# A change to a kernel

A Trainium2 kernel in Tile. Each change is traced through the code before it is run; then its result is given, and at the end why.

## The inputs

From the reference program:

~~~python
D_MODEL = 1024
BATCH = 1
SEQ = 1024
DEPTH = 2
HEAD_DIM = 64
N_HEADS = 4
GROUP_W = N_HEADS * HEAD_DIM
N_GROUPS = 4
D_MIX = N_GROUPS * GROUP_W
ROPE_THETA = 10000.0
ATT_BLOCK = 128
NEG = -1e30
LN_EPS = 1e-5
A_KV_HEADS = 2
A_WINDOW = 128
B_CONV = 4
B_CHUNK = 128
B_FBIAS_LO = 3.0
B_FBIAS_HI = 6.0
C_CHUNK = 64
C_EPS = 1e-6
CMP_LEN = 32
CMP_STRIDE = 16
SLC_LEN = 64
N_SEL = 8
NSA_WINDOW = 512
SLC_QBLOCK = 32
FORCE_SCORE = 1e6
DN_ALPHA = (2.0 * DEPTH) ** 0.25
DN_BETA = (8.0 * DEPTH) ** -0.25
SPLITS = (
    ('a_q', GROUP_W), ('a_k', A_KV_HEADS * HEAD_DIM), ('a_v', A_KV_HEADS * HEAD_DIM), ('a_z', GROUP_W),
    ('b_qk', 2 * GROUP_W), ('b_v', GROUP_W), ('b_if', 2 * N_HEADS), ('b_o', GROUP_W), ('b_z', GROUP_W),
    ('c_q', GROUP_W), ('c_f', GROUP_W), ('c_i', GROUP_W), ('c_z', GROUP_W),
    ('d_q', GROUP_W), ('d_kv', 6 * HEAD_DIM), ('d_g', 3 * N_HEADS), ('d_z', GROUP_W),
)
N_COLS = sum(size for _, size in SPLITS)
def setup_inputs(seed: int = 0) -> dict:
    key = jax.random.key(seed)
    ks = jax.random.split(key, 17)
    f32 = jnp.float32
    nrm = lambda k, shape, s: s * jax.random.normal(k, shape, f32)
    x = jax.random.normal(ks[0], (BATCH, SEQ, D_MODEL), f32)
    ln0_g = 1.0 + nrm(ks[1], (D_MODEL,), 0.02)
    ln0_b = nrm(ks[2], (D_MODEL,), 0.02)
    w_in = nrm(ks[3], (DEPTH, D_MODEL, N_COLS), D_MODEL ** -0.5)
    off_f = _col_offset('b_if') + N_HEADS
    b_in = nrm(ks[4], (DEPTH, N_COLS), 0.02)
    b_in = b_in.at[:, off_f:off_f + N_HEADS].add(jnp.linspace(B_FBIAS_LO, B_FBIAS_HI, N_HEADS, dtype=f32))
    a_sinks = nrm(ks[5], (DEPTH, N_HEADS), 0.5)
    b_conv_w = nrm(ks[6], (DEPTH, B_CONV, 2 * GROUP_W), B_CONV ** -0.5)
    b_conv_b = nrm(ks[7], (DEPTH, 2 * GROUP_W), 0.02)
    c_lb = nrm(ks[8], (DEPTH, GROUP_W), 0.5)
    c_norm_g = 1.0 + nrm(ks[9], (DEPTH, GROUP_W), 0.02)
    d_cmp_pe = nrm(ks[10], (DEPTH, 2, CMP_LEN, HEAD_DIM), 0.02)
    d_cmp_w1 = nrm(ks[11], (DEPTH, 2, CMP_LEN * HEAD_DIM, HEAD_DIM), (CMP_LEN * HEAD_DIM) ** -0.5)
    d_cmp_w2 = nrm(ks[12], (DEPTH, 2, HEAD_DIM, HEAD_DIM), HEAD_DIM ** -0.5)
    w_out = nrm(ks[13], (DEPTH, D_MIX, D_MODEL), DN_BETA * D_MIX ** -0.5)
    ln_g = 1.0 + nrm(ks[14], (DEPTH, D_MODEL), 0.02)
    ln_b = nrm(ks[15], (DEPTH, D_MODEL), 0.02)
    return {'x': x, 'ln0_g': ln0_g, 'ln0_b': ln0_b, 'w_in': w_in, 'b_in': b_in, 'a_sinks': a_sinks,
            'b_conv_w': b_conv_w, 'b_conv_b': b_conv_b, 'c_lb': c_lb, 'c_norm_g': c_norm_g,
            'd_cmp_pe': d_cmp_pe, 'd_cmp_w1': d_cmp_w1, 'd_cmp_w2': d_cmp_w2, 'w_out': w_out,
            'ln_g': ln_g, 'ln_b': ln_b}
def setup_inputs(seed=0):
    import zlib
    import numpy as np
    out = dict(_drawn_inputs(seed))
    spreads = {}
    factors = {'a_sinks': 8.0,
     'b_conv_b': 8.0,
     'c_lb': 6.222,
     'c_norm_g': 8.0,
     'd_cmp_pe': 8.0,
     'd_cmp_w1': 3.998}
    for name, (base, spread) in spreads.items():
        noise = np.random.default_rng([zlib.crc32(name.encode()), seed]).standard_normal(out[name].shape)
        drawn = base * np.exp(spread * noise) if base else spread * noise
        out[name] = jnp.asarray(drawn.astype(out[name].dtype))
    for name, factor in factors.items():
        out[name] = (out[name] * factor).astype(out[name].dtype)
    return out
~~~

## The kernel

This version passes the check below. Parts that the changes do not touch are left out, as marked.

~~~python
import math
from contextlib import ExitStack
import numpy as np
import concourse.bass as bass
import concourse.tile as tile
from concourse import mybir
from concourse._compat import with_exitstack
F32 = mybir.dt.float32
F32R = mybir.dt.float32r
BF16 = mybir.dt.bfloat16
I8 = mybir.dt.int8
AF = mybir.ActivationFunctionType
OP = mybir.AluOpType
AX = mybir.AxisListType
PSUM = bass.MemoryType.PSUM
T, D, DEPTH = 1024, 1024, 2
# ... lines 17 to 23 stand in the diff
LN_EPS = 1e-5
C_EPS = 1e-6
ALPHA = (2.0 * DEPTH) ** 0.25
# ... lines 27 to 76 left out
def consts():
# ... lines 78 to 97 left out
    cur = t // 64
    forced = (j == 0) | (j == cur) | (j == cur - 1)
    keep = np.where(forced | (j > cur), 0.0, 1.0)
    add = np.where(j > cur, NEG, np.where(forced, 1e6, 0.0))
# ... lines 102 to 110 left out
    sel = np.zeros((128, 4, 128), np.float32)
# ... lines 112 to 115 left out
def bc(ap, n, axis):
    dims = [list(x) for x in ap.ap]
    dims.insert(1 + axis, [0, n])
    return bass.AP(tensor=ap.tensor, offset=ap.offset, ap=dims)
# ... lines 120 to 122 left out
def tile_hybrid(ctx, tc, I, out, dbg=None, depth=DEPTH):
    nc = tc.nc
    V, S, G, PE, SY = nc.vector, nc.scalar, nc.gpsimd, nc.tensor, nc.sync
    def f(ap):
        return ap.bitcast(F32)
    const = ctx.enter_context(tc.tile_pool(name="const", bufs=1))
    fix = ctx.enter_context(tc.tile_pool(name="fix", bufs=1))
    wp = ctx.enter_context(tc.tile_pool(name="wp", bufs=2))
    sm = ctx.enter_context(tc.tile_pool(name="sm", bufs=1))
    mp = ctx.enter_context(tc.tile_pool(name="mp", bufs=1))
    pj = ctx.enter_context(tc.tile_pool(name="pj", bufs=2, space=PSUM))
    psS = ctx.enter_context(tc.tile_pool(name="psS", bufs=3, space=PSUM))
# ... lines 135 to 149 stand in the diff
        st = sm.tile([128, 2, 6], F32, tag="st", name="st", bufs=2)
        for j in range(2):
            V.bn_stats(out=st[:, j, :], in_=x_t[:, j * 512:(j + 1) * 512])
        mv = sm.tile([128, 2], F32, tag="mv", name="mv", bufs=2)
        V.bn_aggr(out=mv, in_=st)
        ve = sm.tile([128, 4], F32, tag="ve", name="ve", bufs=2)
        V.tensor_scalar(ve[:, 0:1], mv[:, 1:2], LN_EPS, None, op0=OP.add)
        S.activation(out=ve[:, 1:2], in_=ve[:, 0:1], func=AF.Ln)
        S.activation(out=ve[:, 2:3], in_=ve[:, 1:2], func=AF.Exp, scale=-0.5)
        V.tensor_tensor(ve[:, 1:2], ve[:, 2:3], ve[:, 2:3], op=OP.mult)
        V.tensor_tensor(ve[:, 1:2], ve[:, 1:2], ve[:, 0:1], op=OP.mult)
        V.tensor_scalar(ve[:, 1:2], ve[:, 1:2], -0.5, 1.5, op0=OP.mult, op1=OP.add)
        V.tensor_tensor(ve[:, 3:4], ve[:, 1:2], ve[:, 2:3], op=OP.mult)
        V.scalar_tensor_tensor(x_t, x_t, mv[:, 0:1], gb[0], op0=OP.subtract, op1=OP.mult)
        V.scalar_tensor_tensor(x_t, x_t, ve[:, 3:4], gb[1], op0=OP.mult, op1=OP.add)
    def load_gb(g, b, tag=None):
        if tag is not None:
            gb2 = mp.tile([128, 2, D], F32, tag=tag, name="gb2")
            gb = [gb2[:, 0, :], gb2[:, 1, :]]
        else:
            gb = [mp.tile([128, D], F32, tag="P", name="gb", bufs=PB) for _ in range(2)]
# ... lines 171 to 200 stand in the diff
            ps = pj.tile([128, 512], F32, tag="pj", name="ps_t")
            for i in range(4):
                PE.transpose(ps[:, i * 128:(i + 1) * 128], h_t[:, (4 * j + i) * 128:(4 * j + i + 1) * 128], ident)
# ... lines 204 to 207 left out
            V.tensor_tensor(lo, p3, f(hi), op=OP.subtract)
    def load_piece(src, n):
        w = wp.tile([128, 2, 2, 276], F32R, tag="W", name="w_split", bufs=WB)
        wr = wp.tile([128, 2, 276], F32, tag="wraw", name="w_raw", bufs=2)
        hi, lo, w3 = w[:, 0, :, :n], w[:, 1, :, :n], wr[:, :, :n]
        SY.dma_start(w3, src.rearrange("p (k n) -> p k n", k=2))
        S.copy(out=hi, in_=w3)
        G.tensor_tensor(lo, w3, f(hi), op=OP.subtract)
        return hi, lo
    def load_in(l, ch):
# ... lines 218 to 229 stand in the diff
                b = hT['lo'][:, k, t * 128:(t + 1) * 128]
                hi, lo = W[k // 2][0][:, k % 2, :], W[k // 2][1][:, k % 2, :]
                PE.matmul(ps[:, :n], a, hi, start=(k == 0), stop=False)
                PE.matmul(ps[:, :n], a, lo, start=False, stop=False)
                PE.matmul(ps[:, :n], b, hi, start=False, stop=(k == 7))
            evac(t, ps[:, :n], bias)
    def proj_feat(l, ch, evac):
        n = len(CHUNKS[ch])
        W = load_in(l, ch)
        for m in range(n // 128):
            ps = pj.tile([128, 512], F32, tag="pj", name="ps_f")
            for k in range(8):
                a = W[k // 2][0][:, k % 2, m * 128:(m + 1) * 128]
                b = W[k // 2][1][:, k % 2, m * 128:(m + 1) * 128]
# ... lines 244 to 248 left out
            evac(m, ps)
    def sigmoid_to(e, src, nb):
        S.activation(out=e, in_=src, func=AF.Exp, scale=-1.0, bias=nb)
        V.tensor_scalar(e, e, BIG, None, op0=OP.min)
        S.activation(out=e, in_=e, func=AF.Ln, bias=1.0)
        S.activation(out=e, in_=e, func=AF.Exp, scale=-1.0)
    def rope(dst, src, H, ctab, stab, P=128):
        t1 = sm.tile([128, 4, 64], F32, tag="rp1", name="rp1")[:P, :H]
        t2 = sm.tile([128, 4, 64], F32, tag="rp2", name="rp2")[:P, :H]
        G.tensor_tensor(t1.rearrange("p h (z d) -> p (h z) d", z=2), src.rearrange("p h (z d) -> p (h z) d", z=2),
                        bc(ctab, 2 * H, 0), op=OP.mult)
        sb = bc(stab, H, 0)
        G.tensor_tensor(t2[:, :, 0:32], src[:, :, 32:64], sb, op=OP.mult)
        G.tensor_tensor(t2[:, :, 32:64], src[:, :, 0:32], sb, op=OP.mult)
        G.tensor_tensor(dst[:, :, 0:32], t1[:, :, 0:32], t2[:, :, 0:32], op=OP.subtract)
        G.tensor_tensor(dst[:, :, 32:64], t1[:, :, 32:64], t2[:, :, 32:64], op=OP.add)
    def stack_k(src, dst, P, w, extra=None):
        H = src.shape[1]
        ps = psT.tile([64, 4, 128], F32, tag="T", name="ps_k")
        for h in range(H):
            PE.transpose(ps[:, h, :P], src[:, h, :], ident[:P, :P])
        S.copy(out=dst[0:64], in_=ps[:, :H, :w])
        if extra is not None:
            S.copy(out=extra, in_=ps[:, 0, :w])
        V.tensor_tensor(dst[64:128], ps[:, :H, :w], f(dst[0:64]), op=OP.subtract)
    def stack_q(q_t):
        ps = psT.tile([64, 512], F32, tag="T", name="ps_q")
        for h in range(NH):
            PE.transpose(ps[:, h * 128:(h + 1) * 128], q_t[:, 64 * h:64 * h + 64], ident)
        A1 = mp.tile([128, 4, 128], F32R, tag="A1", name="A1", bufs=AB)
        A2 = mp.tile([80, 4, 128], F32R, tag="A2", name="A2", bufs=AB)
        a1 = A1.rearrange("p a b -> p (a b)")
        S.activation(out=a1[0:64], in_=ps, func=AF.Copy, scale=HD ** -0.5)
        V.tensor_scalar(a1[64:128], ps, HD ** -0.5, None, op0=OP.mult)
        V.scalar_tensor_tensor(A2[0:64].rearrange("p a b -> p (a b)"), ps, HD ** -0.5, f(a1[0:64]),
                               op0=OP.mult, op1=OP.subtract)
        return A1, A2
    def scores(i, k0, A1, A2, kcols, Kblk, weigh, win, sink=None):
        nk = i + 1 - k0
        n0 = nk if nk <= 4 else (nk + 1) // 2
        cuts = [(0, n0 * 128)] + ([(n0 * 128, nk * 128)] if n0 < nk else [])
        lo_mask = win and (i - k0) * 128 == win
        stt = sm.tile([128, 4, 2, 4], F32, tag="stt", name="stt", bufs=3)
        P = []
        for c, (a, b) in enumerate(cuts):
            n = b - a
            hb = 4 if n <= 128 else 2 if n <= 256 else 1
            Pc = [mp.tile([128, 2, 512], F32, tag="P", name="P", bufs=PB) for _ in range(2)]
            P.append(Pc)
            for h0 in range(0, NH, hb):
                Sp = psS.tile([128, 512], F32, tag="S", name="S_ps")[:, :hb * n].rearrange("p (h k) -> p h k", h=hb)
# ... lines 300 to 338 left out
        for c, (a, b) in enumerate(cuts):
            for h in SCALE_ORDER:
                p_ = P[c][h // 2][:, h % 2, :b - a]
# ... lines 342 to 346 left out
    def values(sc, Vt, O, first, last):
        k0, cuts, P = sc
        nk = cuts[-1][1] // 128
        for c, (a, b) in enumerate(cuts):
            for kb in range(a // 128, b // 128):
                ps = psT.tile([128, 4, 128], F32, tag="T", name="ps_pt")
                for h in range(NH):
                    PE.transpose(ps[:, h, :], P[c][h // 2][:, h % 2, kb * 128 - a:kb * 128 - a + 128], ident)
                PT = mp.tile([128, 4, 128], F32, tag="PT", name="PT", bufs=PTB)
# ... lines 356 to 363 left out
    lay, hd = {}, {}
    def groups(stage):
        l, hf = stage // 2, stage % 2
        T0 = NTH * hf
# ... lines 368 to 372 left out
        fb = lay['fb']
        gi = sm.tile([128, NTH, 20], F32, tag="gi", name="gi")
        def pb(ch, m):
            j = FB[ch] + m
            return fb[:, 0, j:j + 1], fb[:, 1, j:j + 1]
        def new_y():
            return mp.tile([128, 2, 2, TH], F32R, tag="Y", name="Y")
        def y_split(Y, t, yf):
            y3 = yf.rearrange("p (a b) -> p a b", a=2)
            hi = Y[:, 0, :, t * 128:(t + 1) * 128]
            S.copy(out=hi, in_=y3)
            G.tensor_tensor(Y[:, 1, :, t * 128:(t + 1) * 128], y3, f(hi), op=OP.subtract)
        def out_proj(grp, Y, first):
            W = [load_piece(I['w_out'][l, grp, j], 256) for j in range(4)]
            for t in range(NTH):
                for c2 in range(2):
                    ps = pj.tile([128, 512], F32, tag="pj", name="ps_o")
                    for j in range(2):
                        hi, lo = W[2 * c2 + j]
                        o_ = ps[:, j * 256:(j + 1) * 256]
                        for k in range(2):
                            a = Y[:, 0, k, t * 128:(t + 1) * 128]
                            b = Y[:, 1, k, t * 128:(t + 1) * 128]
                            PE.matmul(o_, a, hi[:, k, :], start=(k == 0 and j == 0), stop=False)
                            PE.matmul(o_, a, lo[:, k, :], start=False, stop=False)
                            PE.matmul(o_, b, hi[:, k, :], start=False, stop=(k == 1 and j == 1))
                    a_ = acc[:, t, c2 * 512:(c2 + 1) * 512]
                    if first:
                        V.scalar_tensor_tensor(a_, a_, ALPHA, ps, op0=OP.mult, op1=OP.add)
                    else:
                        V.tensor_tensor(a_, a_, ps, op=OP.add)
            if dbg is not None and l == 0:
                yb = mp.tile([128, 2, TH], F32, tag="P", name="dbg_y", bufs=PB)
                V.tensor_tensor(yb, f(Y[:, 0]), f(Y[:, 1]), op=OP.add)
                SY.dma_start(dbg[hf, :, 2 * grp:2 * grp + 2, :], yb)
        def proj_silu(ch, Z, scale=None):
            def ev(m, ps):
# ... lines 410 to 412 left out
                if scale is not None:
                    V.tensor_scalar(z, z, scale(m), None, op0=OP.mult)
                V.scalar_tensor_tensor(z, ps, b, z, op0=OP.add, op1=OP.mult)
            proj_feat(l, ch, ev)
        def new_z(nm):
            return mp.tile([128, 2, TH], F32, tag="Z", name=nm)
        def ev_q(dst):
            def ev(t, ps, bias):
                qt = sm.tile([128, 4, 64], F32, tag="qt", name="qt")
                V.tensor_tensor(qt, ps.rearrange("p (h d) -> p h d", h=4), bias[:, :256].rearrange("p (h d) -> p h d", h=4),
                                op=OP.add)
                rope(dst[:, t, :].rearrange("p (h d) -> p h d", h=4), qt, 4, cos[:, T0 + t, :], sin[:, T0 + t, :])
            return ev
        def ev_kv(dst, Vt, extra=None, rest=None, T1=T0):
            def ev(t, ps, bias):
                kt = sm.tile([128, 2, 64], F32, tag="qt", name="kt")
                V.tensor_tensor(kt.rearrange("p a b -> p (a b)"), ps[:, 0:128], bias[:, 0:128], op=OP.add)
                V.tensor_tensor(Vt[:, T1 + t].rearrange("p a b -> p (a b)"), ps[:, 128:256], bias[:, 128:256], op=OP.add)
                if rest is not None:
                    V.tensor_tensor(rest[:, t, :], ps[:, 256:276], bias[:, 256:276], op=OP.add)
                kr = sm.tile([128, 2, 64], F32, tag="kr", name="kr")
                rope(kr, kt, 2, cos[:, T0 + t, :], sin[:, T0 + t, :])
                c_ = slice((T1 + t) * 128, (T1 + t + 1) * 128)
                stack_k(kr, dst[:, 0:2, c_], 128, 128, extra=None if extra is None else extra[0:64, c_])
            return ev
        def group_D():
# ... lines 439 to 448 stand in the diff
                    h_t = mp.tile([128, D], F32, tag="P", name="h_t", bufs=PB)
                    SY.dma_start(h_t, I['x'][(T0 + t) * 128:(T0 + t + 1) * 128, :] if l == 0 else hd[hf][t])
                if l == 0:
                    norm(h_t, gb)
                    if hf == 1:
                        SY.dma_start(hd[1][t], h_t)
                to_feature(h_t, t)
            if hf == 0:
                lay['Vd'] = mp.tile([128, NT, 2, 64], F32, tag="Vd", name="Vd")
                lay['KD'] = mp.tile([128, 3, T], F32R, tag="KD", name="KD")
                G.dma_start(lay['KD'][64:80, 2, :], I['onehot'])
                lay['vc'] = sm.tile([64, 64], F32, tag="vc", name="vc")
                G.memset(lay['vc'], 0.0)
# ... lines 462 to 474 stand in the diff
            if hf == 1:
                for z, rows in enumerate(kv_rows):
                    G.tensor_copy(XT[rows, z, 0:16], xtail[rows])
            def ev_dx(m, ps):
                b, nb = pb('dx', 0)
                for z, rows in enumerate(kv_rows):
                    S.activation(out=XT[rows, z, 16:528], in_=ps[rows], func=AF.Identity, bias=b[rows])
                    if hf == 0:
                        G.tensor_copy(xtail[rows], XT[rows, z, 512:528])
# ... lines 484 to 487 left out
            w1 = [mp.tile([128, 16, 64], F32, tag="P", name="w1", bufs=PB) for _ in range(2)]
# ... lines 489 to 493 left out
            Hps = psO.tile([128, 256], F32, tag="O", name="Hps")
# ... lines 495 to 498 left out
            hb = sm.tile([128, 1], F32, tag="hb", name="hb")
# ... lines 500 to 502 left out
            hs = sm.tile([128, 32], F32, tag="hs", name="hs")
            sigmoid_to(hs, hx, 0.0)
            V.tensor_tensor(hx, hx, hs, op=OP.mult)
            c_ps = [psS.tile([32, 64], F32, tag="S", name="c_ps") for _ in range(2)]
            for z in range(2):
                PE.matmul(c_ps[z][0:nb_, :], hx[64 * z:64 * z + 64, 0:nb_], w2[64 * z:64 * z + 64, :], start=True, stop=True)
            V.tensor_copy(vc[32 * hf:32 * hf + nb_, :], c_ps[1][0:nb_, :])
            kc = sm.tile([32, 2, 64], F32, tag="Ad", name="kc")
            G.memset(kc, 0.0)
# ... lines 512 to 519 stand in the diff
            yield 'mix'
            if stage > 0:
                for t in range(NTH):
                    SY.dma_start(acc[:, t, :], hd[hf][t])
            def front(t):
                i = T0 + t
                A1, A2 = stack_q(qd[:, t, :])
                Sc = psS.tile([128, 512], F32, tag="S", name="Sc")
                Sc3 = Sc[:, :4 * nc_].rearrange("p (h n) -> p h n", h=4)
# ... lines 529 to 535 left out
                P3 = Pc[:, :, :nc_]
# ... lines 537 to 544 left out
                if hf == 1:
# ... lines 546 to 553 left out
                    V.tensor_tensor(im[:, 0, :], im[:, 0, :], impk[:, t, 0, :], op=OP.mult)
                    V.tensor_tensor(im[:, 0, :], im[:, 0, :], impk[:, t, 1, :], op=OP.add)
                    V.max(out=im[:, 1, 0:8], in_=im[:, 0, :])
                    V.match_replace(out=im[:, 2, :], in_to_replace=im[:, 1, 0:8], in_values=im[:, 0, :], imm_value=-3e38)
                    V.tensor_tensor(im[:, 3, :], im[:, 0, :], im[:, 2, :], op=OP.is_equal)
                    V.tensor_scalar(im[:, 3, :], im[:, 3, :], NEG, None, op0=OP.mult)
                V.tensor_tensor(P3, P3, gs[:, t, :, 0:1].to_broadcast([128, 4, nc_]), op=OP.mult)
                k0 = max(0, i - 4)
                win = scores(i, k0, A1, A2, lambda h, a, b: KD[:, 1, 128 * k0 + a:128 * k0 + b], None,
                             gs[:, t, :, 2], 512)
                return A1, A2, Pc, im, win
            def middle(t, fr):
                A1, A2, Pc, im, win = fr
                if hf == 1:
                    mt = psT.tile([128, 128], F32, tag="T", name="mt")
                    PE.transpose(mt[0:16, :], im[:, 3, :], ident)
                    V.tensor_copy(A2[64:80], bc(mt[0:16, :], 4, 0))
                slc = scores(T0 + t, 0, A1, A2, lambda h, a, b: KD[:, 0, a:b], KD[0:80, 2, :] if hf else None,
                             gs[:, t, :, 1], 0)
                pcT = psT.tile([64, 4, 128], F32, tag="T", name="pcT")
                for h in range(NH):
                    PE.transpose(pcT[0:nc_, h, :], Pc[:, h, :nc_], ident)
                PcT = mp.tile([128, 4, 128], F32, tag="PT", name="PcT", bufs=PTB)
                S.copy(out=PcT[0:nc_], in_=pcT[0:nc_])
                O = psO.tile([128, 256], F32, tag="O", name="O")
# ... lines 579 to 584 left out
            for t in range(NTH):
                slc, O = middle(t, fr)
# ... lines 587 to 592 left out
                yf = sm.tile([128, 256], F32, tag="yf", name="yf", bufs=2)
# ... lines 594 to 598 left out
        def group_C():
            Vc = mp.tile([128, NTH, 256], F32, tag="Vrec", name="Vc")
# ... lines 601 to 623 left out
            KQ = mp.tile([128, 2, NTH, 2, 128], F32, tag="KQ", name="KQ")
# ... lines 625 to 649 left out
                E = [mp.tile([128, 4, 256], F32, tag="P", name="E", bufs=PB) for _ in range(2)]
# ... lines 651 to 677 left out
                    SAB = [psS.tile([128, 4, 2, 64], F32, tag="S", name="S_ab") for _ in range(2)]
# ... lines 679 to 710 left out
            for c in range(NTH):
# ... lines 712 to 715 left out
                O = psO.tile([128, 256], F32, tag="O", name="Oc")
                for ct in range(2):
                    for hh in range(2):
                        h = 2 * ct + hh
                        rows = slice(64 * hh, 64 * hh + 64)
# ... lines 721 to 724 left out
                if i < NT - 1:
                    kt_ps = psT.tile([128, 256], F32, tag="T", name="kt_ps")
# ... lines 727 to 730 left out
                    s_ps = psT.tile([128, 2, 64], F32, tag="T", name="s_ps")
# ... lines 732 to 742 left out
                sq = sm.tile([128, 256], F32, tag="sq", name="sq")
                S.activation(out=sq, in_=O, func=AF.Square)
                ms = psT.tile([128, 256], F32, tag="T", name="ms")
                for hh in range(2):
                    rows = slice(64 * hh, 64 * hh + 64)
# ... lines 748 to 754 left out
                yf = sm.tile([128, 256], F32, tag="yf", name="yfc", bufs=2)
# ... lines 756 to 760 left out
        def group_A():
            if hf == 0:
                lay['Va'] = mp.tile([128, NTH + 1, 2, 64], F32, tag="Va", name="Va")
                lay['KA'] = mp.tile([128, 2, TH + 128], F32R, tag="KA", name="KA")
                lay['sk'] = sm.tile([128, 2, NH], F32, tag="sk", name="sk")
                SY.dma_start(lay['sk'][:, 0, :], row_bc(I['sinks'][l]))
                V.tensor_scalar(lay['sk'][:, 1, :], lay['sk'][:, 0, :], -1.0, None, op0=OP.mult)
            Va, KA, sk = lay['Va'], lay['KA'], lay['sk']
            if hf == 1:
                G.tensor_copy(Va[:, 0], Va[:, NTH])
                G.tensor_copy(KA[:, :, 0:128], f(KA[:, :, TH:]))
            proj_tok(l, 'akv', ev_kv(KA, Va, T1=1))
            yield
            qa = mp.tile([128, NTH, 256], F32, tag="q", name="qa")
            proj_tok(l, 'aq', ev_q(qa))
            yield
            Y = new_y()
            yield 'mix'
            def front(t):
                i = T0 + t
                A1, A2 = stack_q(qa[:, t, :])
                k0 = max(0, i - 1)
                return scores(i, k0, A1, A2,
                              lambda h, a, b: KA[:, h // 2, 128 * (k0 - T0 + 1) + a:128 * (k0 - T0 + 1) + b], None,
                              None, 128, sink=sk)
            fr = front(0)
            for t in range(NTH):
# ... lines 788 to 790 left out
                O = psO.tile([128, 256], F32, tag="O", name="Oa")
                values(sc, lambda kb, g: Va[:, kb - T0 + 1, g, :], O, True, True)
# ... lines 793 to 795 left out
                yf = sm.tile([128, 256], F32, tag="yf", name="yfa", bufs=2)
                V.tensor_tensor(yf.rearrange("p (a b) -> p a b", a=2), O.rearrange("p (a b) -> p a b", a=2),
                                Za[:, :, t * 128:(t + 1) * 128], op=OP.mult)
                y_split(Y, t, yf)
# ... lines 800 to 807 stand in the diff
                lay['cw'] = sm.tile([128, 4, 5], F32, tag="cw", name="cw")
# ... lines 809 to 815 stand in the diff
                def ev(m, ps):
                    j = base + m
                    b, nb = pb('bq' if base == 0 else 'bk', m)
                    if m == 0:
                        lay['xc'] = mp.tile([128, 2, 3 + TH], F32, tag="ca", name="xc")
                    xc = lay['xc'][:, m, :]
                    G.tensor_copy(xc[:, 0:3], ctail[:, j, :])
                    S.activation(out=xc[:, 3:], in_=ps, func=AF.Identity, bias=b)
                    if hf == 0:
# ... lines 825 to 837 left out
            lf = mp.tile([128, 4, 128], F32, tag="PT", name="lf", bufs=PTB)
# ... lines 839 to 847 left out
            r_ps = psT.tile([128, 2, 128], F32, tag="T", name="r_ps")
            for z in range(2):
                PE.transpose(r_ps[:, z, :], lf[:, z, :], ident)
            R = mp.tile([128, 4, 128], F32, tag="A2", name="R", bufs=AB)
            rB, rU, rM, rE = (R[:, z, :] for z in range(4))
# ... lines 853 to 855 left out
            V.tensor_tensor_scan(rM, rU, rU, NEG, op0=OP.max, op1=OP.max)
            V.memset(rk, 0.0)
            if hf == 1:
                V.tensor_copy(rk[0:4, 0:1], mcar[0:4, :])
            for c in range(NTH):
                p_ = slice(32 * c, 32 * c + 4)
                dst = rk[32 * c + 32:32 * c + 36, 0:1] if c < NTH - 1 else mcar[0:4, :]
                V.tensor_scalar(dst, rM[p_, 127:128], rk[p_, 0:1], rB[p_, 127:128], op0=OP.max, op1=OP.add)
            V.tensor_scalar(rM, rM, rk[:, 0:1], None, op0=OP.max)
# ... lines 865 to 874 stand in the diff
                i = T0 + c
                cs_ = slice(c * 128, (c + 1) * 128)
                p_ = slice(32 * c, 32 * c + 4)
                SW = [psS.tile([128, 512], F32, tag="S", name="SW") for _ in range(2)]
                for hh in range(2):
                    PE.matmul(SW[hh][:, 0:256].rearrange("p (h t) -> p h t", h=2), identb, bc(masks[:, 2, :], 2, 0),
                              start=True, stop=False)
                    for ct in range(2):
                        h = 2 * ct + hh
                        PE.matmul(SW[hh][:, ct * 128:(ct + 1) * 128], sel[p_, h * 128:(h + 1) * 128], rM[p_, :],
                                  start=False, stop=(ct == 1))
                for ct in range(2):
                    for hh in range(2):
                        rows = slice(64 * hh, 64 * hh + 64)
                        PE.matmul(SW[hh][:, 256 + ct * 128:256 + (ct + 1) * 128], QK[rows, 2 + ct, cs_], QK[rows, ct, cs_],
                                  start=True, stop=True)
# ... lines 891 to 936 stand in the diff
                    sb = mp.tile([128, 2, TH], F32, tag="ca", name="sb")
                    def ev_bo(m, ps):
                        b, nb = pb('bo', m)
                        s = sb[:, m, :]
                        sigmoid_to(s, ps, nb)
# ... lines 942 to 948 stand in the diff
                        PE.transpose(kt_ps[:, p * 128:(p + 1) * 128], QK[:, 2 + p, cs_], ident)
# ... lines 950 to 965 stand in the diff
            gb = load_gb(I['ln_g'][l], I['ln_b'][l], 'KQ')
# ... lines 967 to 972 stand in the diff
        return [group_D(), group_C(), group_A(), group_B()]
    def projections(g_, n):
        for _ in range(n):
            if next(g_) == 'mix':
                return True
        return False
# ... lines 979 to 993 stand in the diff
    a = {}
    a['x'] = np.ascontiguousarray(g['x'].reshape(T, D))
    a['ln0_g'], a['ln0_b'], a['ln_g'], a['ln_b'] = g['ln0_g'], g['ln0_b'], g['ln_g'], g['ln_b']
# ... lines 997 to 999 left out
    a['b_col'] = np.concatenate([g['b_in'][:, CHUNKS[ch]].reshape(L, -1, 128).transpose(0, 2, 1) for ch in FEAT], -1)
    wo = g['w_out'][:, Y_ROWS, :].reshape(L, 4, 2, 128, 4, 256)
# ... lines 1002 to 1016 left out
def build(arrays, depth=DEPTH, debug=False):
    import concourse.bacc as _bacc
    nc = _bacc.Bacc("TRN2", target_bir_lowering=False, num_devices=1)
    I = {k: nc.dram_tensor(f"in_{k}", v.shape, mybir.dt.from_np(v.dtype), kind="ExternalInput").ap()
# ... lines 1021 to 1024 left out
        tile_hybrid(tc, I, out, dbg=dbg, depth=depth)
# ... lines 1026 to 1032 left out
~~~

## The check

Each version is built for the chip and then run in the instruction-level simulator with its race detector on. The run must end, and the outputs must be finite and agree with the reference within bounds. A version can fail by a data race, a semaphore race, a deadlock, NaN or inf, wrong values, a read of memory that it has not written, or a refusal by the build. The simulator fills memory that was never written with NaN and refuses most reads of bytes that still belong to an earlier tile. Tile gives a tile its slot at its first write; tiles of one tag take their slots in the order in which the code first writes them, while other ready work may be reordered; a deadlock over slots is found when the kernel is built. The race detector takes semaphore waits and drains, with what follows from them, as order. Queue order serves between TensorE's matmuls and transposes, except in the row-tile case below; on another engine it does not order a compute instruction's write after an earlier compute instruction's read, whatever the distance. It also counts as data races, when nothing orders them, two engines on one PSUM bank and 32-partition quadrant, reads included; two matmuls from different row tiles of one tiling mode into one bank and quadrant; and two Pool instructions in which different Q7 cores both read or both write the same 16 partitions, the cores being counted from each operand's start partition. A wait on an engine's compute instruction covers its earlier compute instructions. Most reads of SBUF or PSUM bytes last written under another tensor's name are refused, padding included.

## Change 1, to the kernel above

~~~diff
--- before.py
+++ after.py
@@ -17,7 +17,7 @@
 NT = T // 128
 TH = T // 2
 NTH = NT // 2
-WB, AB, PB, PTB, PER_TILE = 5, 2, 7, 4, 1
+WB, AB, PB, PTB, PER_TILE = 6, 2, 6, 4, 1
 SCALE_ORDER, SCALE_ACT = (1, 0, 3, 2), (1, 3)
 HD, NH = 64, 4
 NEG = -1e30
@@ -135,15 +135,14 @@
     psT = ctx.enter_context(tc.tile_pool(name="psT", bufs=2, space=PSUM))
     dram = ctx.enter_context(tc.tile_pool(name="dram", bufs=2, space=bass.MemoryType.DRAM))
     psO = ctx.enter_context(tc.tile_pool(name="psO", bufs=1, space=PSUM))
-    def cload(name, shape, dt=F32):
-        t_ = const.tile(shape, dt, name=name + "_sb")
-        SY.dma_start(t_, I[name])
+    def cload(name, shape, q=SY):
+        t_ = const.tile(shape, F32, name=name + "_sb")
+        q.dma_start(t_, I[name])
         return t_
     def row_bc(src):
         return bass.AP(tensor=src.tensor, offset=src.offset, ap=[[0, 128], [1, src.shape[-1]]])
     acc = fix.tile([128, NTH, D], F32, tag="acc", name="acc")
-    for t in range(NTH):
-        SY.dma_start(acc[:, t, :], I['x'][t * 128:(t + 1) * 128, :])
+    SY.dma_start(acc[:, 0, :], I['x'][0:128, :])
     ident = cload('ident', [128, 128])
     S.preload_act_table_set("natural_log_exp_and_others")
     def norm(x_t, gb):
@@ -171,30 +170,33 @@
         SY.dma_start(gb[0], row_bc(g))
         SY.dma_start(gb[1], row_bc(b))
         return gb
+    gb0 = load_gb(I['ln0_g'], I['ln0_b'])
+    for t in range(1, NTH):
+        S.dma_start(acc[:, t, :], I['x'][t * 128:(t + 1) * 128, :])
+    cos = cload('cos', [128, NT, 32], S)
+    sin = cload('sin', [128, NT, 32], S)
     masks = const.tile([128, 3, 128], BF16, name="masks_bf")
     cmask = const.tile([128, NT, 64], BF16, name="cmask_bf")
     identb = const.tile([128, 128], BF16, name="ident_bf")
-    m_ = mp.tile([128, 512], F32, tag="P", name="m_", bufs=PB)
-    SY.dma_start(m_[:, :384], I['masks'].rearrange("p a b -> p (a b)"))
-    V.tensor_copy(masks.rearrange("p a b -> p (a b)"), m_[:, :384])
-    m_ = mp.tile([128, 512], F32, tag="P", name="m_", bufs=PB)
-    SY.dma_start(m_, I['cmask'].rearrange("p a b -> p (a b)"))
-    V.tensor_copy(cmask.rearrange("p a b -> p (a b)"), m_)
-    V.tensor_copy(identb, ident)
-    rowok = cload('rowok', [128, 1])
-    cos = cload('cos', [128, NT, 32])
-    sin = cload('sin', [128, NT, 32])
-    rope_e = cload('rope_e', [32, 2, 64])
-    impk = cload('impk', [128, NTH, 2, 16])
+    rowok = const.tile([128, 1], F32, name="rowok_sb")
+    rope_e = const.tile([32, 2, 64], F32, name="rope_e_sb")
+    impk = const.tile([128, NTH, 2, 16], F32, name="impk_sb")
     lvm = const.tile([128, 7, 64], I8, name="lvm_i8")
-    m_ = mp.tile([128, 512], F32, tag="P", name="m_", bufs=PB)
-    SY.dma_start(m_[:, :448], I['lvm'])
-    V.tensor_copy(lvm.rearrange("p a b -> p (a b)"), m_[:, :448])
-    sel = cload('sel', [128, 512])
+    sel = const.tile([128, 512], F32, name="sel_sb")
     ones = const.tile([128, 128], F32, name="ones")
-    V.memset(ones, 1.0)
+    G.memset(ones, 1.0)
     c_eps = const.tile([128, 1], F32, name="c_eps")
-    V.memset(c_eps, C_EPS)
+    G.memset(c_eps, C_EPS)
+    G.tensor_copy(identb, ident)
+    def load_consts():
+        for name, dst in (('masks', masks), ('cmask', cmask), ('lvm', lvm)):
+            d2 = dst.rearrange("p a b -> p (a b)")
+            n = d2.shape[1]
+            m_ = mp.tile([128, 512], F32, tag="P", name="m_", bufs=PB)
+            SY.dma_start(m_[:, :n], I[name] if name == 'lvm' else I[name].rearrange("p a b -> p (a b)"))
+            G.tensor_copy(d2, m_[:, :n])
+        for name, dst in (('rowok', rowok), ('rope_e', rope_e), ('impk', impk), ('sel', sel)):
+            SY.dma_start(dst, I[name])
     hT = {}
     def to_feature(h_t, t):
         for j in range(2):
@@ -218,12 +220,14 @@
         n = len(CHUNKS[ch])
         o = 8 * CH_OFF[ch]
         return [load_piece(I['w_in'][l, :, o + 2 * q_ * n:o + 2 * (q_ + 1) * n], n) for q_ in range(4)]
-    def proj_tok(l, ch, evac):
+    def proj_tok(l, ch, evac, before=None):
         n = len(CHUNKS[ch])
         W = load_in(l, ch)
         bias = wp.tile([128, 276], F32, tag="bias", name="bias")
         SY.dma_start(bias[:, :n], row_bc(I['b_row'][l, CH_OFF[ch]:CH_OFF[ch] + n]))
         for t in range(NTH):
+            if before is not None:
+                before(t)
             ps = pj.tile([128, 512], F32, tag="pj", name="ps_p")
             for k in range(8):
                 a = hT['hi'][:, k, t * 128:(t + 1) * 128]
@@ -439,10 +443,10 @@
             hT['hi'] = fix.tile([128, 8, TH], F32R, tag="hThi", name="hT_hi")
             hT['lo'] = fix.tile([128, 8, TH], F32R, tag="hTlo", name="hT_lo")
             if l == 0:
-                gb = load_gb(I['ln0_g'], I['ln0_b'])
+                gb = gb0 if hf == 0 else load_gb(I['ln0_g'], I['ln0_b'])
                 if hf == 1:
                     hd[1] = dram.tile([NTH, 128, D], F32, tag="hs1", name="hd1")
-            for t in range(NTH):
+            def bring(t):
                 if stage == 0:
                     h_t = acc[:, t, :]
                 else:
@@ -462,13 +466,11 @@
                 lay['Kc'] = sm.tile([128, 1, 64], F32R, tag="Kc", name="Kc")
                 lay['xtail'] = sm.tile([128, 16], F32, tag="xtail", name="xtail")
             Vd, KD, vc, Kc, xtail = (lay[k] for k in ('Vd', 'KD', 'vc', 'Kc', 'xtail'))
-            proj_tok(l, 'dkv', ev_kv(KD, Vd, KD[:, 2, :], gi))
+            qd = mp.tile([128, NTH, 256], F32, tag="q", name="qd")
+            proj_tok(l, 'dq', ev_q(qd), bring)
+            if stage == 0:
+                load_consts()
             yield
-            gs = sm.tile([128, NTH, NH, 3], F32, tag="gs", name="gs")
-            gsv = gs.rearrange("p t a b -> p t (a b)")
-            S.activation(out=gsv, in_=gi[:, :, 0:12], func=AF.Exp, scale=-1.0)
-            V.tensor_scalar(gsv, gsv, 1.0, None, op0=OP.add)
-            V.reciprocal(gsv, gsv)
             XT = mp.tile([128, 2, 544], F32, tag="ca", name="XT")
             SY.dma_start(XT[:, :, 528:544], I['pe'][l])
             kv_rows = (slice(0, 64), slice(64, 128))
@@ -512,8 +514,12 @@
             V.tensor_copy(kc[0:nb_, 0, :], c_ps[0][0:nb_, :])
             rope(kc[:, 1:2, :], kc[:, 0:1, :], 1, rope_e[:, hf, 0:32], rope_e[:, hf, 32:64], P=32)
             stack_k(kc[:, 1:2, :], Kc[:, :, 32 * hf:32 * hf + 32], 32, 32)
-            qd = mp.tile([128, NTH, 256], F32, tag="q", name="qd")
-            proj_tok(l, 'dq', ev_q(qd))
+            proj_tok(l, 'dkv', ev_kv(KD, Vd, KD[:, 2, :], gi))
+            gs = sm.tile([128, NTH, NH, 3], F32, tag="gs", name="gs")
+            gsv = gs.rearrange("p t a b -> p t (a b)")
+            S.activation(out=gsv, in_=gi[:, :, 0:12], func=AF.Exp, scale=-1.0)
+            V.tensor_scalar(gsv, gsv, 1.0, None, op0=OP.add)
+            V.reciprocal(gsv, gsv)
             yield
             Y = new_y()
             nc_ = 32 * (hf + 1)
@@ -800,8 +806,12 @@
                 yield
             out_proj(0, Y, False)
         def group_B():
-            Vb = mp.tile([128, NTH, 256], F32, tag="Vrec", name="Vb")
-            proj_tok(l, 'bv', lambda t, ps, bias: V.tensor_tensor(Vb[:, t, :], ps, bias[:, :256], op=OP.add))
+            Vb = mp.tile([128, NTH, NH, 65], F32, tag="Vrec", name="Vb")
+            G.memset(Vb[:, :, :, 64:65], 1.0)
+            def ev_bv(t, ps, bias):
+                V.tensor_tensor(Vb[:, t, :, 0:64], ps.rearrange("p (h d) -> p h d", h=4),
+                                bias[:, :256].rearrange("p (h d) -> p h d", h=4), op=OP.add)
+            proj_tok(l, 'bv', ev_bv)
             yield
             QK = mp.tile([128, 4, TH], F32, tag="KQ", name="QK")
             if hf == 0:
@@ -809,7 +819,8 @@
                 SY.dma_start(lay['cw'], I['convw'][l])
                 lay['ct'] = sm.tile([128, 4, 3], F32, tag="ctail", name="ctail")
                 G.memset(lay['ct'], 0.0)
-                lay['Cs'] = sm.tile([128, 2, 2, 64], F32, tag="Cs", name="Cs")
+                lay['Cs'] = sm.tile([128, 2, 2, 65], F32, tag="Cs", name="Cs")
+                G.memset(lay['Cs'], 0.0)
                 lay['m'] = sm.tile([128, 1], F32, tag="mcar", name="mcar")
             cw, ctail, Cs, mcar = lay['cw'], lay['ct'], lay['Cs'], lay['m']
             def ev_conv(base):
@@ -865,10 +876,12 @@
             V.scalar_tensor_tensor(rB, rB, -1.0, rM, op0=OP.mult, op1=OP.subtract)
             V.tensor_scalar(rM, rM, -1.0, None, op0=OP.mult)
             V.tensor_scalar(rE, rM, rk[:, 0:1], None, op0=OP.add)
-            u_ps = psT.tile([128, 128], F32, tag="T", name="u_ps")
-            PE.transpose(u_ps, rU, ident)
-            uc = sm.tile([128, 128], F32, tag="uc", name="uc")
-            V.tensor_copy(uc, u_ps)
+            u_ps = psT.tile([128, 2, 128], F32, tag="T", name="u_ps")
+            PE.transpose(u_ps[:, 0, :], rU, ident)
+            PE.transpose(u_ps[:, 1, :], rB, ident)
+            uc = sm.tile([128, 2, 128], F32, tag="uc", name="uc")
+            V.tensor_copy(uc[:, 0, :], u_ps[:, 0, :])
+            S.activation(out=uc[:, 1, :], in_=u_ps[:, 1, :], func=AF.Exp)
             Y = new_y()
             yield 'mix'
             def front(c):
@@ -891,46 +904,47 @@
                 W = mp.tile([128, 4, 128], F32, tag="A1", name="Wb", bufs=AB)
                 for h in range(NH):
                     S.activation(out=W[:, h, :], in_=SW[h % 2][:, (h // 2) * 128:(h // 2 + 1) * 128], func=AF.Exp,
-                                 bias=uc[:, 32 * c + h:32 * c + h + 1])
+                                 bias=uc[:, 0, 32 * c + h:32 * c + h + 1])
                 wl = sm.tile([128, 2, 4], F32, tag="wl", name="wl", bufs=3)
                 G.tensor_copy(wl[:, 0, :], W[:, :, 127])
                 PTb = mp.tile([128, 4, 128], F32, tag="PT", name="PTb", bufs=PTB)
                 for hh in range(2):
                     V.tensor_tensor(PTb[:, hh:4:2, :], W[:, hh:4:2, :], SW[hh][:, 256:512].rearrange("p (c t) -> p c t", c=2),
                                     op=OP.mult)
-                xb = psT.tile([128, 2, 2, 128], F32, tag="T", name="xb")
-                for z, row in ((0, rE), (1, rB)):
-                    for p in range(2):
-                        PE.matmul(xb[:, z, p, :], sel[p_, 256 * p + 64:256 * p + 192], row[p_, :], start=True, stop=True)
-                WE = mp.tile([128, 2, 2, 128], F32, tag="PT", name="WE", bufs=PTB)
+                qw = None
+                xb = psT.tile([128, 2, 128], F32, tag="T", name="xb")
+                for p in range(2):
+                    PE.matmul(xb[:, p, :], sel[p_, 256 * p + 64:256 * p + 192], rE[p_, :], start=True, stop=True)
+                WE = sm.tile([128, 2, 128], F32, tag="sq", name="WE")
                 S.activation(out=WE, in_=xb, func=AF.Exp)
-                G.tensor_copy(wl[:, 1, 0:2], WE[:, 0, :, 127])
-                qw = None
+                G.tensor_copy(wl[:, 1, 0:2], WE[:, :, 127])
                 if i > 0:
                     qw = sm.tile([128, 2, 128], F32, tag="qe", name="qw", bufs=2)
-                    G.tensor_tensor(qw, QK[:, 0:2, cs_], WE[:, 0], op=OP.mult)
-                return PTb, WE, qw, wl
+                    G.tensor_tensor(qw, QK[:, 0:2, cs_], WE, op=OP.mult)
+                return PTb, qw, wl
             nx = front(0)
             for c in range(NTH):
                 i = T0 + c
                 cs_ = slice(c * 128, (c + 1) * 128)
-                PTb, WE, qw, wl = nx
+                PTb, qw, wl = nx
                 if c < NTH - 1:
                     nx = front(c + 1)
-                ND = psO.tile([128, 2, 2, 128], F32, tag="O", name="ND")
-                for z in range(2):
-                    for h in range(NH):
-                        rows = slice(64 * (h % 2), 64 * (h % 2) + 64)
-                        PE.matmul(ND[rows, z, h // 2, :], Vb[:, c, 64 * h:64 * h + 64] if z == 0 else ones[:, 0:64],
-                                  PTb[:, h, :], start=(z == 0 and h < 2), stop=(i == 0 and z == 1 and h >= 2))
-                        if i > 0:
-                            PE.matmul(ND[rows, z, h // 2, :], Cs[rows, h // 2, z, :], qw[rows, h // 2, :],
-                                      start=False, stop=(z == 1 and h >= 2))
-                dn = sm.tile([128, 2, 128], F32, tag="sq", name="dn")
-                S.activation(out=dn, in_=ND[:, 1], func=AF.Abs)
-                V.tensor_tensor(dn, dn, WE[:, 1], op=OP.max)
-                V.reciprocal(dn, dn)
-                V.tensor_tensor(dn, dn, ND[:, 0], op=OP.mult)
+                ND = psO.tile([128, NH, 65], F32, tag="O", name="ND")
+                if i > 0:
+                    for p in range(2):
+                        PE.matmul(ND[:, 2 * p:2 * p + 2, :], qw[:, p, :], Cs[:, p], start=(p == 0), stop=False)
+                for h in range(NH):
+                    PE.matmul(ND[:, h, :], PTb[:, h, :], Vb[:, c, h, :], start=(i == 0 and h == 0), stop=(h == NH - 1))
+                dn = sm.tile([128, 2, NH], F32, tag="dn", name="dn", bufs=2)
+                V.tensor_copy(dn[:, 0, :], ND[:, :, 64])
+                V.scalar_tensor_tensor(dn[:, 0, :], dn[:, 0, :], -1.0, dn[:, 0, :], op0=OP.mult, op1=OP.max)
+                V.tensor_tensor(dn[:, 0, :], dn[:, 0, :], uc[:, 1, 32 * c:32 * c + 4], op=OP.max)
+                V.reciprocal(dn[:, 1, :], dn[:, 0, :])
+                hb = sm.tile([128, NH, 64], F32, tag="hb4", name="hb4")
+                V.tensor_tensor(hb, ND[:, :, 0:64], dn[:, 1, :].unsqueeze(2).to_broadcast([128, NH, 64]), op=OP.mult)
+                h_ps = psT.tile([128, 2, 128], F32, tag="T", name="h_ps")
+                for p in range(2):
+                    PE.transpose(h_ps[:, p, :], hb[:, 2 * p:2 * p + 2, :].rearrange("p a b -> p (a b)"), ident)
                 if c == 0:
                     Zb = new_z("Zb")
                     proj_silu('bz', Zb)
@@ -942,7 +956,7 @@
                         G.tensor_tensor(Zb[:, m, :], Zb[:, m, :], s, op=OP.mult)
                     proj_feat(l, 'bo', ev_bo)
                 yf = sm.tile([128, 256], F32, tag="yf", name="yfb", bufs=2)
-                G.tensor_tensor(yf.rearrange("p (a b) -> p a b", a=2), dn, Zb[:, :, cs_], op=OP.mult)
+                V.tensor_tensor(yf.rearrange("p (a b) -> p a b", a=2), h_ps, Zb[:, :, cs_], op=OP.mult)
                 if i < NT - 1:
                     kt_ps = psT.tile([128, 256], F32, tag="T", name="ktb_ps")
                     for p in range(2):
@@ -950,16 +964,18 @@
                     kw = sm.tile([128, 4, 64], F32, tag="kh", name="kw")
                     V.tensor_tensor(kw, kt_ps.rearrange("p (h d) -> p h d", h=4),
                                     wl[:, 0, :].unsqueeze(2).to_broadcast([128, 4, 64]), op=OP.mult)
-                    s_ps = psT.tile([128, 2, 2, 64], F32, tag="T", name="sb_ps")
+                    s_ps = psT.tile([128, 2, 65], F32, tag="T", name="sb_ps")
                     for h in range(NH):
-                        for z in range(2):
-                            PE.matmul(s_ps[64 * (h % 2):64 * (h % 2) + 64, h // 2, z, :], kw[:, h, :],
-                                      Vb[:, c, 64 * h:64 * h + 64] if z == 0 else ones[:, 0:64], start=True, stop=True)
-                    for p in range(2):
+                        PE.matmul(s_ps[64 * (h % 2):64 * (h % 2) + 64, h // 2, :], kw[:, h, :], Vb[:, c, h, :],
+                                  start=True, stop=True)
+                    for hh in range(2):
+                        rows = slice(64 * hh, 64 * hh + 64)
                         if i == 0:
-                            V.tensor_copy(Cs[:, p], s_ps[:, p])
+                            V.tensor_copy(Cs[rows, :, hh, :], s_ps[rows])
                         else:
-                            V.scalar_tensor_tensor(Cs[:, p], Cs[:, p], wl[:, 1, p:p + 1], s_ps[:, p], op0=OP.mult, op1=OP.add)
+                            for p in range(2):
+                                V.scalar_tensor_tensor(Cs[rows, p, hh, :], Cs[rows, p, hh, :], wl[rows, 1, p:p + 1], s_ps[rows, p, :],
+                                                       op0=OP.mult, op1=OP.add)
                 y_split(Y, c, yf)
                 yield
             out_proj(1, Y, False)
@@ -967,6 +983,7 @@
             if l < depth - 1:
                 hd[hf] = dram.tile([NTH, 128, D], F32, tag=f"hs{hf}", name=f"hs{hf}")
             for t in range(NTH):
+                yield
                 norm(acc[:, t, :], gb)
                 dst = out[(T0 + t) * 128:(T0 + t + 1) * 128, :] if l == depth - 1 else hd[hf][t]
                 SY.dma_start(dst, acc[:, t, :])
@@ -979,15 +996,20 @@
     todo = (g_ for stage in range(2 * depth) for g_ in groups(stage))
     cur = next(todo)
     projections(cur, 99)
+    late = None
     while cur is not None:
         ahead = next(todo, None)
         done = ahead is None
         for t in range(NTH):
             next(cur)
+            if late is not None:
+                next(late, None)
             if not done:
                 done = projections(ahead, PER_TILE if t < NTH - 1 else 99)
+        if late is not None:
+            next(late, None)
         next(cur, None)
-        cur = ahead
+        late, cur = cur, ahead
 def prep(inputs):
     g = {k: np.asarray(v) for k, v in inputs.items()}
     L = g['w_in'].shape[0]
~~~

### Trace

1. Hunks, in order.
   - Constants: `WB` 5→6, `PB` 7→6 (tags W, P).
   - Prologue: `cload` takes a queue; `acc` tiles 1 to 3 and `cos`/`sin` load from ScalarE's queue; `gb0` takes two P slots.
   - Constants become bare tiles filled by `load_consts`; memsets and the `identb` copy go to GpSimd.
   - `proj_tok` gains `before`.
   - `group_D`: `bring(t)` becomes a callback; `dq` goes first, `dkv` and `gs` after the compression.
   - `group_B`: `Vb` is [128,4,4,65] with a ones column; `Cs` is [128,2,2,65], zeroed; `uc` gets a second plane, exp of rB; `xb` loses z; `WE` moves to tag sq; `ND` is [128,4,65]; `h_ps` transposes back; the state update is per half.
   - End of `group_B`: a `yield` stands before every `norm(acc[:, t, :], gb)`.
   - Driver: `late` holds the previous group's generator and is advanced after each `next(cur)`.

2. W and P space. A W slot is 2·2·276·4 = 4416 B and a P slot 2·512·4 = 4096 B, so the swap adds 320 B. `uc` adds 512 B, `hb4` takes 1024 B, and `Vb` adds 64 B. The total cannot be formed because other tiles are left out. This stays a small unknown.

3. Are constants written before use? `cos` and `sin` load in the prologue, ahead of `ev_q`. `bring(0)` needs `ident` and `gb0`, both loaded earlier. `masks`, `rope_e`, `impk`, `sel`, `rowok` are written by `load_consts()` after `dq` of stage 0; the printed reads come later (`rope(kc...)` reads `rope_e` after that call). The printed read of `identb` is in B's `front`. The names match their tiles. No gap.

4. Does `dq` read `hT` before `bring` fills it? `before(t)` precedes the matmuls of each t, and those read only columns `t * 128:(t + 1) * 128`. `dkv` follows with all four columns present. `gi` is written in `dkv` through `rest`, then read by the `gs` activation. The order holds.

5. New `ND`. It takes 4·65·4 = 1040 B, one bank. For i = 0 the h = 0 matmul starts, and h = 1..3 find clear bits and overwrite. For i > 0, p = 0 starts over columns 0 to 129, p = 1 overwrites 130 to 259, then the PTb matmuls accumulate. Only one start is used in `ND`'s bank, which the Trainium skill's account of `first_mm` requires of groups open at once in one bank and quadrant. `qw[:, p, :]` has 128 rows against `Cs[:, p]`; rows 0-63 feed hh = 0 only because `G.memset(lay['Cs'], 0.0)` left the off-diagonal blocks zero and updates write `Cs[rows, :, hh, :]`. The product is right.

6. `s_ps`. Each matmul has K = 128 and a 64-wide column tile, so the row tile is the same. h = 0 and 2 share quadrants with disjoint columns, each `start=True` and single, so nothing is lost. Column 64 of `Vb` supplies the sum of kw. `scalar_tensor_tensor` has one PSUM tensor, and `wl[rows]` starts in the same quadrant as `Cs[rows]`. Legal.

7. Denominator. |ND[:, :, 64]| is max(-x, x), in token rows; `uc[:, 1, 32 * c:32 * c + 4]` is exp(rB) transposed, also in token rows. `h_ps[:, p, :]` becomes features by tokens, matching `Zb[:, :, cs_]`. The padding rows of rB come from left-out lines, so their exp cannot be judged.

8. Now the generators. B after 'mix' yields once per c. Four `next(cur)` calls leave B at the yield of c = 3. The following `next(cur, None)` runs `out_proj(1, Y, False)`, `load_gb(..., 'KQ')`, the `dram.tile`, enters `for t in range(NTH)`, and stops at the new `yield` with t = 0. No norm has been traced. In the earlier version that call ran all four norms and stores.

9. Who resumes it? `late, cur = cur, ahead`. For stage 0, cur becomes D of stage 1, parked at 'mix'. The first trip is `next(cur)`, then `next(late, None)`. What does that `next(cur)` do? It resumes after `yield 'mix'`: `if stage > 0:` then `SY.dma_start(acc[:, t, :], hd[hf][t])` for all four t. So the code writes new data into all of `acc` before `norm(acc[:, 0, :], gb)` of stage 0 is traced. Tile keeps code order for these accesses: the out_proj sums are overwritten, then norm t = 0 reads stage 1's ln0 output. Trips t = 1, 2, 3 do the same for tiles 1 to 3, and the stores put these into `hd[0]`. The mixed result of stage 0 is lost, and stage 1's own residual has been normalised in place before its `out_proj`. These are finite, wrong values.

10. Does the order at stage 2 and 3 repeat it? Yes: D of stages 2 and 3 also has `stage > 0`, so B of stages 1 and 2 loses its sums. The stage 2 late norms write `out` rows 0 to 511 (l = 1, hf = 0), from stage 3's input.

11. Last trip. With cur = B of stage 3, `ahead = next(todo, None)` is None. The loop runs four `next(cur)`, then `next(cur, None)` stops at the yield before norm t = 0 as in step 8. Then `late, cur = B, None` and `while cur is not None` ends. Is there a drain of `late` afterwards? The diff shows `def prep(inputs):` on the next line, so no. The four norms and `SY.dma_start(dst, acc[:, t, :])` to `out` rows 512 to 1023 are never traced. Half of the output is never written, on every schedule.

12. Would the build refuse? `gb2` is loaded but unread at the end, a plain unused tile. For earlier stages `gb2` holds tag KQ until the fourth late norm, while C's `KQ` is first written in C's projections, possibly traced sooner. The yields before that write stand in left-out lines. The remaining norms need `acc`, `gb2` and their small tiles of `sm`, so they may be reordered forward; no cycle is shown.

13. Races. `acc`'s overwrite against the out_proj adds is ordered by Tile's dependency tracking, as are the late norms and `hd` stores. `hd[0]` is fully stored during stage 1's D, before stage 2's `bring` reads it during stage 1's B. No unordered access appears.

14. Weighing. Two faults are certain: the residual `acc` reloaded before the late norm (step 9), and output rows 512 to 1023 never stored (step 11). Neither depends on timing. The first gives finite wrong numbers in the upper half; the second leaves memory that was never written, which holds NaN, in the output. The run should end normally, after which the finiteness test is expected to trip on the unwritten half; if the output buffer instead starts finite, the same version fails as wrong values. The forecast is a failure, by NaN in an output first.

Verdict before the run: it produces NaN or inf (chance of passing: 3 in 100).

### Result

The version produced NaN or inf.

~~~text
output 0 (1, 1024, 1024): relative error nan (under 2e-2 is asked for); farthest at (0, 512, 0): nan for 1.8401362895965576; 524288 of 1048576 elements are not finite
~~~

## Trying a fix

Step 11 found it: the last B generator is never drained, so `out` rows 512 to 1023 stay unwritten, matching the first bad index (0, 512, 0) and 524288 of 1048576 non-finite elements. Step 9's early `acc` reload is a second fault, hidden by the nan, and is mended too.

~~~diff
--- before.py
+++ after.py
@@ -525,7 +525,4 @@
             nc_ = 32 * (hf + 1)
             yield 'mix'
-            if stage > 0:
-                for t in range(NTH):
-                    SY.dma_start(acc[:, t, :], hd[hf][t])
             def front(t):
                 i = T0 + t
@@ -590,4 +587,6 @@
             fr = front(0)
             for t in range(NTH):
+                if stage > 0:
+                    SY.dma_start(acc[:, t, :], hd[hf][t])
                 slc, O = middle(t, fr)
                 if t < NTH - 1:
@@ -1002,7 +1001,7 @@
         done = ahead is None
         for t in range(NTH):
-            next(cur)
             if late is not None:
                 next(late, None)
+            next(cur)
             if not done:
                 done = projections(ahead, PER_TILE if t < NTH - 1 else 99)
@@ -1011,4 +1010,6 @@
         next(cur, None)
         late, cur = cur, ahead
+    for _ in late:
+        pass
 def prep(inputs):
     g = {k: np.asarray(v) for k, v in inputs.items()}
~~~

Each trip now traces late norm t and its store before D reloads `acc[:, t, :]`, and the last generator is drained, so every output row is stored. All four reloads should precede D's `out_proj`, if its left-out yield closes each tile, as is likely. No tile is added. The risks left are `gb2` holding tag KQ while C asks for it, which already built, and wrong values in B that nan may have hidden. Chance of passing: 85 in 100.

The patched version passed the check.

The patched version passed the check and was not run on a chip. The pass confirms the drain and the per-tile reload together; neither was tested alone, and that D yields once per tile remains a reading of left-out lines, as the forecast said. The patch cures both faults and keeps the late norms spread over the next group's tiles. It gives up the early reload of all of `acc`: each tile's load is now traced at its place in D's loop.

## Why change 1 failed

The deciding rule is Python's, read off the printed driver: a suspended generator emits only the code it is resumed through, so each new `yield` needs a resumption, after the loop as well. Before the change no `yield` stood in the norm loop, and one closing `next(cur, None)` traced all four norms and stores.

The second fault has its own rule: Tile orders conflicting accesses to one tile as the code traces them, so it keeps a reload traced ahead of a norm on the same slice ahead of it. Before the change the next group's projections were traced up to its `yield 'mix'` during B's trips, but all four norms were traced before that group was resumed past it, where the reload stands.

A chip would be harmed too (not run): no instruction writes the missing rows, so they would hold whatever the buffer held, and the sums in `acc` would be overwritten in the traced order.

The trace in hindsight. The forecast was right. Step 11 decided it: the final generator is left suspended and the printed driver has no drain after the loop. The result confirms it by count and by place.

Step 9's second fault, `acc` reloaded before the late norms, follows from the printed driver and the printed reload after `yield 'mix'`, but no run tests it separately: the failing result names only the non-finite half, and the patched version mends both faults at once. Steps 2, 7 and 12 left space, padding rows and the `KQ` slot open on left-out lines. The pass of the patched version, which keeps those tiles and the late norms, shows that none of the three fails this check.

To carry over. When work in a generator is moved behind a new `yield`, count the resumptions the driver gives it, including for the last group after the loop ends, and check what the next group writes to shared buffers such as `acc` before each resumption.
